# A change to a kernel

A Trainium2 kernel in Tile. Each change is traced through the code before it is run; then its result is given, and at the end why.

## The inputs

From the reference program:

~~~python
D_MODEL = 1024
BATCH = 1
SEQ = 1024
DEPTH = 1
DA_HEADS = 4
DA_QK_DIM = 64
DA_V_DIM = 2 * DA_QK_DIM
DA_QK_WIDTH = DA_HEADS * 2 * DA_QK_DIM
DA_WIDTH = DA_HEADS * DA_V_DIM
DN_HEADS = 4
DN_K_DIM = 128
DN_V_DIM = 128
DN_WIDTH = DN_HEADS * DN_V_DIM
DN_QKV_WIDTH = DN_HEADS * (2 * DN_K_DIM + DN_V_DIM)
CONV_WIDTH = 4
CHUNK = 64
MIX_WIDTH = DA_WIDTH + DN_WIDTH
D_FF = 4 * D_MODEL
Q_BLOCK = 128
EPS = 1e-6
IN_WIDTH = 2 * DA_QK_WIDTH + DA_WIDTH + DN_QKV_WIDTH + DN_WIDTH + 2 * DN_HEADS
SPLIT_1 = DA_QK_WIDTH
SPLIT_2 = SPLIT_1 + DA_QK_WIDTH
SPLIT_3 = SPLIT_2 + DA_WIDTH
SPLIT_4 = SPLIT_3 + DN_QKV_WIDTH
SPLIT_5 = SPLIT_4 + DN_WIDTH
SPLIT_6 = SPLIT_5 + DN_HEADS
kernel_name = "hymba_diffattn_gdn_sqrelu"
_drawn_inputs = setup_inputs
def setup_inputs(seed: int = 0) -> dict:
    key = jax.random.key(seed)
    ks = jax.random.split(key, 20)
    f32 = jnp.float32
    nrm = lambda k, shape, s: jax.random.normal(k, shape, f32) * s
    dt = jnp.exp(jax.random.uniform(ks[12], (DEPTH, DN_HEADS), f32, math.log(1e-3), math.log(1e-1)))
    return {
        "x": jax.random.normal(ks[0], (BATCH, SEQ, D_MODEL), f32),
        "norm1_w": 1.0 + nrm(ks[1], (DEPTH, D_MODEL), 0.02),
        "w_in": nrm(ks[2], (DEPTH, D_MODEL, IN_WIDTH), D_MODEL ** -0.5),
        "lambda_q1": nrm(ks[3], (DEPTH, DA_QK_DIM), 0.1),
        "lambda_k1": nrm(ks[4], (DEPTH, DA_QK_DIM), 0.1),
        "lambda_q2": nrm(ks[5], (DEPTH, DA_QK_DIM), 0.1),
        "lambda_k2": nrm(ks[6], (DEPTH, DA_QK_DIM), 0.1),
        "q_norm_w": 1.0 + nrm(ks[7], (DEPTH, DA_QK_DIM), 0.02),
        "k_norm_w": 1.0 + nrm(ks[8], (DEPTH, DA_QK_DIM), 0.02),
        "da_out_norm_w": 1.0 + nrm(ks[9], (DEPTH, DA_V_DIM), 0.02),
        "conv_w": nrm(ks[10], (DEPTH, CONV_WIDTH, DN_QKV_WIDTH), CONV_WIDTH ** -0.5),
        "A_log": jnp.log(jax.random.uniform(ks[11], (DEPTH, DN_HEADS), f32, 1.0, 16.0)),
        "dt_bias": dt + jnp.log(-jnp.expm1(-dt)),
        "dn_out_norm_w": 1.0 + nrm(ks[13], (DEPTH, DN_V_DIM), 0.02),
        "w_out": nrm(ks[14], (DEPTH, MIX_WIDTH, D_MODEL), MIX_WIDTH ** -0.5),
        "norm2_w": 1.0 + nrm(ks[15], (DEPTH, D_MODEL), 0.02),
        "w_up": nrm(ks[16], (DEPTH, D_MODEL, D_FF), D_MODEL ** -0.5),
        "w_down": nrm(ks[17], (DEPTH, D_FF, D_MODEL), D_FF ** -0.5),
    }
def setup_inputs(seed=0):
    import zlib
    import numpy as np
    out = dict(_drawn_inputs(seed))
    spreads = {}
    factors = {'lambda_q1': 4.156,
     'lambda_k1': 3.019,
     'lambda_q2': 8.0,
     'q_norm_w': 5.334,
     'k_norm_w': 5.876,
     'da_out_norm_w': 5.063,
     'dn_out_norm_w': 7.342,
     'norm2_w': 3.504}
    for name, (base, spread) in spreads.items():
        noise = np.random.default_rng([zlib.crc32(name.encode()), seed]).standard_normal(out[name].shape)
        drawn = base * np.exp(spread * noise) if base else spread * noise
        out[name] = __import__('jax').numpy.asarray(drawn.astype(out[name].dtype))
    for name, factor in factors.items():
        out[name] = (out[name] * factor).astype(out[name].dtype)
    return out
~~~

## The kernel

This version passes the check below. Parts that the changes do not touch are left out, as marked.

~~~python
import math
from contextlib import ExitStack
import concourse.bass as bass
import concourse.tile as tile
from concourse import mybir
from concourse.masks import make_identity
from concourse._compat import with_exitstack
F32 = mybir.dt.float32
F32R = mybir.dt.float32r
BF16 = mybir.dt.bfloat16
AF = mybir.ActivationFunctionType
ALU = mybir.AluOpType
AX = mybir.AxisListType
PSUM = bass.MemoryType.PSUM
DRAM = bass.MemoryType.DRAM
P = 128
SEQ = 1024
DM = 1024
KB = DM // P
NT = SEQ // P
HEADS = 4
DQK = 64
FF = 4096
EPS = 1e-6
LAM_INIT = 0.8 - 0.6 * math.exp(0.0)
UC = 260
NORM_START = 12000.0
INVERSES = 650.0
BEGIN = -8400.0
BEFORE = dict(P=BEGIN + 2000.0)
SCAN_START = 24000.0
AHEAD = 3
MODES = 270.0
SLACK = 300.0
PE_SLACK = 500.0
class Task:
    def __init__(self, prio, gen, group):
        self.prio, self.gen, self.group = prio, gen, group
        self.done, self.ready, self.want, self.issued = None, 0.0, None, None
class Interleave:
    HOP = 180.0
    def __init__(self, now):
        self.now = self.t = self.clock = now
        self.free = dict.fromkeys("SVGP", now)
        self.held, self.streams, self.tasks, self.count, self.open = {}, [], [], 0, {}
    def add(self, prio, gen, delay=0.0, res=None):
        self.streams.append([prio, self.count, gen, self.now + delay, res])
# ... lines 48 to 52 left out
    def task(self, prio, gen, group=None):
        self.count += 1
        x = Task((prio, self.count), gen, group)
        x.ready = self.t + self.HOP
        self.open[group] = self.open.get(group, 0) + 1
        self.tasks.append(x)
        self.go_on(x)
        return x
# ... lines 61 to 73 left out
    def starts(self):
        found = []
        for x in self.tasks:
# ... lines 77 to 79 left out
            else:
                t = self.at(x.want)
                if t is not None:
                    found.append((max(x.ready, t, self.clock), x, t))
        return found
    def step(self, to):
        while True:
# ... lines 87 to 92 left out
            if isinstance(x.want, tuple):
# ... lines 94 to 98 left out
                x.ready = max(x.ready, self.t + self.HOP)
# ... lines 100 to 105 left out
    def hold(self, res, until=1e12):
        self.held[res] = until
    def leave(self, res):
        self.held[res] = self.t + self.HOP
    def first(self, name):
        both = ("qsc", "rsc") if name == "sc" else [(name, i) for i in range(2)]
        return min(both, key=lambda x: self.held.get(x, 0.0))
    def bank(self, name, at=0.0):
        yield at, [name]
# ... lines 115 to 127 stand in the diff
        while self.streams or self.tasks:
            event = self.step(self.now)
            if event is None and not self.streams:
                break
            at = [self.at(x[3]) for x in self.streams]
            at = [1e12 if t is None else max(t, self.until(x[4])) for t, x in zip(at, self.streams)]
            i = next((i for m in (PE_SLACK, 0.0) for i, t in enumerate(at) if t <= self.now - m), None)
            if i is None:
                nxt = min([*at, 1e12 if event is None else event])
# ... lines 137 to 145 left out
def act(n, accum=False):
    return "S", 55.0 + 0.83 * n + (280.0 if accum else 0.0)
def vec(n, extra=0.0):
    return "V", 68.0 + 1.045 * n + extra
def powr(n):
    return "G", 400.0 + 158.0 * n
def load(latency=2500.0):
    return "P", 480.0, latency
STORE = "G", 590.0, 4200.0
def when(f):
    return lambda: -1e12 if f() else None
# ... lines 157 to 163 left out
):
    nc = tc.nc
    V, S, G, T = nc.vector, nc.scalar, nc.gpsimd, nc.tensor
# ... lines 167 to 171 left out
    dram = ctx.enter_context(tc.tile_pool(name="dram", bufs=1, space=DRAM))
    hpool = ctx.enter_context(tc.tile_pool(name="hpool", bufs=1))
    wctx = ctx.enter_context(ExitStack())
    wpool = wctx.enter_context(tc.tile_pool(name="wpool", bufs=1, side="right"))
# ... lines 176 to 184 left out
        pool, shape, dt, bufs = FORMS[tag]
# ... lines 186 to 190 left out
    for tag in ("wraw", "wL0", 0, 1, 2, "wL1", "padL", "wH0", "nss", "nr", "nrt", 3, "wH1", "padH"):
        if tag in FORMS:
            ahead[tag] = laid(tag)
        elif tag in range(4):
            smalls.append((wpool, whpool)[tag // 3].tile([P, 32], F32, name=f"small{tag}"))
        else:
            (wpool if tag == "padL" else whpool).tile([P, 8 if tag == "padL" else 80], F32, name=tag)
    zg_d = dram.tile([NT, P, 512], F32, name="zg_d")
    park_d = dram.tile([HEADS, NT, P, 5, P], F32, name="park_d")
    mixn_d = dram.tile([NT, P, 512], F32, name="mixn_d")
    mixa_d = dram.tile([NT, P, 256], F32, name="mixa_d")
# ... lines 202 to 208 stand in the diff
    ud = {i: dram.tile([FF // 512, P, 2, 512], F32, name=f"ud{i}") for i in range(1, 8)}
    hH = hpool.tile([P, KB, SEQ], F32R, name="hH")
    hL = hpool.tile([P, KB, SEQ], F32R, name="hL")
    def load_unit(src, k0=0, nk=KB):
        width = src.shape[-1]
        wh, wl = staged("wH"), staged("wL")
# ... lines 215 to 217 left out
        for k in range(0, nk, st):
            raw = laid("wraw")[:, :st * width].rearrange("p (k c) -> p k c", k=st)
            nc.sync.dma_start(raw, src[:, k0 + k:k0 + k + st, :])
            S.copy(wh[:, k:k + st, :], raw)
            V.tensor_tensor(wl[:, k:k + st, :], raw, wh[:, k:k + st, :].bitcast(F32), ALU.subtract)
# ... lines 223 to 228 left out
    def nat(ps, tb, w, c0, c1, k0=0, nk=KB):
# ... lines 230 to 244 left out
    def rstd(o, ss, scale, eps, pool, tag, n):
        t = pool.tile([P, n], F32, tag=tag, name=tag) if pool else laid(tag)
        V.tensor_scalar(t, ss, scale, eps, ALU.mult, ALU.add)
        G.tensor_tensor(o, t, neghalf[:, :n], ALU.pow)
# ... lines 249 to 263 left out
    pj = pctx.enter_context(tc.tile_pool(name="pj", bufs=2, space=PSUM))
    p1ctx = ctx.enter_context(ExitStack())
    ph = p1ctx.enter_context(tc.tile_pool(name="ph", bufs=2, space=PSUM, side="right"))
    pm = p1ctx.enter_context(tc.tile_pool(name="pm", bufs=2, space=PSUM, side="right"))
    pt_ = p1ctx.enter_context(tc.tile_pool(name="pt_", bufs=2, space=PSUM, side="right"))
    spctx = ExitStack()
    sp = spctx.enter_context(tc.tile_pool(name="sp", bufs=1, reuse_waits="tile"))
    gpctx = ExitStack()
    gp = gpctx.enter_context(tc.tile_pool(name="gp", bufs=1))
    n1ctx = ExitStack()
    n1 = n1ctx.enter_context(tc.tile_pool(name="n1", bufs=1, side="right"))
    ab = const.tile([P, NT, 8], F32, name="ab")
    def z_unit():
        ops = [staged(t).rearrange("p (k c) -> p k c", k=KB) for t in ("wH", "wL")]
        raws = []
        for k in range(0, KB, 2):
            raw = n1.tile([P, 2 * UC], F32, tag="wraw", name="wraw", bufs=8)
# ... lines 281 to 286 left out
    def load_xT(tb, parts=1):
# ... lines 288 to 317 left out
        ps = pool.tile([P, 512], F32, tag=tag, name="ps_z")
# ... lines 319 to 328 left out
        ps = pool.tile([P, 512], F32, tag=tag, name="ps_z")
# ... lines 330 to 334 left out
    def z_gate(tb, u, ps, raw=False):
# ... lines 336 to 359 left out
    def z_square(tb):
        ss = n1.tile([P, 1], F32, tag="nss", name="nss", bufs=4)
        S.activation(xts[tb], xts[tb], AF.Square, accum_out=ss)
# ... lines 363 to 368 left out
        S.activation(diags[tb], ident, AF.Copy, scale=roots[tb])
    def z_spread(tb):
        ps = pm.tile([P, 512], F32, tag="pm", name="ps_r")
# ... lines 372 to 406 left out
    with tc.manual_schedule(engines={T.engine, V.engine, S.engine, G.engine}):
# ... lines 408 to 436 left out
        parts = z_scale_parts(3)
# ... lines 438 to 443 left out
        pools = {3: (pj, "pj"), 4: (ph, "ph"), 5: (pt_, "pt"), 6: (pj, "pj"), 7: (ph, "ph")}
# ... lines 445 to 454 left out
        for tb in range(3, NT):
            for u in range(2):
                nxt, at = spread_at.get((tb, u), (None, 0))
                z[tb, u] = z_mm(tb, u, *pools[tb], nxt, at)
                if nxt is not None:
                    parts = z_scale_parts(nxt)
# ... lines 461 to 488 left out
    rows = gp.tile([50, P], F32, name="rows")
# ... lines 490 to 494 left out
    ps = ph.tile([P, 512], F32, tag="ph", name="ps_pv")
# ... lines 496 to 507 left out
    V.tensor_reduce(lams, lamp, axis=AX.X, op=ALU.add)
# ... lines 509 to 515 left out
    cidx = lambda h, c: 8 * h + c
    hc = lambda t: t.rearrange("p (h c) -> p h c", h=4)
    v4 = lambda t: t.rearrange("p (c d) -> p c d", d=P)
# ... lines 519 to 526 left out
    S.activation(hc(beta), bv, AF.Exp, scale=-1.0)
# ... lines 528 to 536 left out
    S.activation(e, au, AF.Exp, scale=-1.0)
# ... lines 538 to 555 left out
    ps = ph.tile([P, 512], F32, tag="ph", name="ps_g")
# ... lines 557 to 574 left out
    def ta(name, bufs, dt=F32):
        return sa.tile([P, 512], dt, tag=name, name=name, bufs=bufs)
    ssq, ssk, rq, bp, kds, vsc = smalls + [sp.tile([P, 32], F32, name=n) for n in ("kds", "vsc")]
# ... lines 578 to 626 left out
    def cols4(t, h, hf):
        return t[:, 8 * h + 4 * hf:8 * h + 4 * hf + 4]
# ... lines 629 to 632 left out
    def transposed(src):
        ps = pt_.tile([P, 512], F32, tag="pt", name="ps_t")
        for c in range(4):
            T.transpose(ps[:, c * P:(c + 1) * P], src[:, c * P:(c + 1) * P], ident)
        return ps
    def gram(l, r):
        ps = pm.tile([P, 512], F32, tag="pm", name="ps_m")
        for c in range(4):
            cs = slice(c * P, (c + 1) * P)
# ... lines 642 to 645 left out
        for hf in range(2):
# ... lines 647 to 672 left out
    for h, hf, y, th in skew(dn_proj(1)):
# ... lines 674 to 676 left out
        ps = transposed(k2)
        psm = gram(k2, k2)
        kn = ta("kn", 2)
# ... lines 680 to 690 left out
        for c in range(4):
            i = cidx(h, 4 * hf + c)
            cs = slice(c * P, (c + 1) * P)
# ... lines 694 to 707 left out
    def horner(hs, hf):
        pb, z = {}, {}
        for h in hs:
            gb = gbs[h]
            for b in range(4):
                bs = slice(32 * b, 32 * b + 32)
                p0 = 32 * h + 8 * b + 4 * hf
                nc.sync.dma_start(v4(gb[bs, :])[:, :, bs], fsg_d[p0:p0 + 4, :].rearrange("c (r k) -> r c k", k=32))
            z[h] = sp.tile([P, 512], F32, tag="lw", name="W", bufs=10)
            V.transpose(z[h], gb)
        for h in hs:
# ... lines 719 to 723 left out
            V.tensor_tensor(v4(pb[h])[:, :, 0:96], v4(ps)[:, :, 0:96], bc_mask(blk)[:, :, 0:96], ALU.mult)
        for m in (96, 64, 32):
            for h in hs:
# ... lines 727 to 730 left out
                zv, pv4 = v4(z[h])[0:m, :, P - m:P], v4(ps)[0:m, :, 0:m]
                if m == 96:
                    V.tensor_tensor(zv, zv, pv4, ALU.subtract)
                else:
                    S.activation(zv, pv4, AF.Copy, scale=-1.0)
        for h in hs:
            V.tensor_tensor(v4(z[h]), v4(z[h]), bc_col(cols4(vsc, h, hf)), ALU.mult)
            W[h, hf] = z[h]
    V.reciprocal(rvs, vsc)
    V.tensor_tensor(neg_eg, neg_eg, rvs, ALU.mult)
    inverse = invert()
    for h, hf, q2 in skew(dn_proj(0)):
# ... lines 743 to 755 stand in the diff
            cs = slice(c * P, (c + 1) * P)
            V.scalar_tensor_tensor(qk[:, cs], psm[:, cs], bp[:, i:i + 1], dts[h, hf][:, cs], ALU.mult, ALU.mult)
        park(h, hf, 4, qk)
        next(inverse, None)
    for _ in inverse:
        pass
    heads = [((h, h + 1), hf) for hf in range(2) for h in (0, 2)]
    for h, hf, v2 in skew(dn_proj(2)):
        vs = ta("kn", 2)
        V.transpose(vs, v2)
        put_blocks(park_d[h, 4 * hf:4 * hf + 4, :, 2, :].rearrange("c p d -> (c p) d"), vs)
        if hf == 0:
            horner(*heads.pop(0))
# ... lines 769 to 775 left out
    pB = s2ctx.enter_context(tc.tile_pool(name="pB", bufs=1, space=PSUM, **left))
# ... lines 777 to 783 left out
    sr = dctx.enter_context(tc.tile_pool(name="sr", bufs=1, **right))
    sdctx = ExitStack()
    sd = sdctx.enter_context(tc.tile_pool(name="sd", bufs=1, **right))
    px = qctx.enter_context(tc.tile_pool(name="px", bufs=1, space=PSUM, **right))
    scctx = ctx.enter_context(ExitStack())
    qsc = scctx.enter_context(tc.tile_pool(name="qsc", bufs=1, space=PSUM, **right))
    flow = Interleave(BEGIN)
    flow.free.update(BEFORE)
# ... lines 792 to 795 left out
    def bank_tile(pool, res, name):
        return pool.tile([P, 512], F32, tag=f"{res[0]}{res[1]}", name=name)
    state = dict(scan=False, proj=False, attn=False, free=False, out=False, o1=0, o2=0, gates=0, begun=0, units=0,
                 rows=0, started=0, popped=0, valued=0, first=False, op=0)
    pools, T_ops = {}, []
    tctx, tpctx = ExitStack(), ExitStack()
    HF = (slice(0, 64), slice(64, 128))
    TR = 110.0
    def fp32(n):
# ... lines 805 to 814 stand in the diff
    def plan(gate, srcs, make):
        job = dict(gate=gate, make=make, n=len(srcs), ready=[])
        jobs.append(job)
        pieces.extend(srcs)
        return job
    def plan_unit(gate, src, k0=0, nk=KB):
# ... lines 821 to 828 left out
    def weight_loads():
        for i, src in enumerate(pieces):
            yield when(lambda i=i: rounds[0] > i - 2)
            t = laid("wraw")[:, :512].rearrange("p (k c) -> p k c", k=src.shape[1])
            yield load(0.0)
            nc.sync.dma_start(t, src)
            landings.append((t, flow.t + 4500.0))
    def weight_rounds():
        i = 0
        for job in jobs:
            yield when(job["gate"])
            for hi, lo in job["make"](job):
                yield lambda i=i: landings[i][1] if len(landings) > i else None
                raw = landings[i][0]
                yield act(512, )
                S.copy(hi, raw)
                yield vec(512)
                V.tensor_tensor(lo, raw, hi.bitcast(F32), ALU.subtract)
                job["ready"].append(flow.t + flow.HOP)
                i += 1
                rounds[0] = i
    def scan():
# ... lines 851 to 862 left out
                rr[h] = sb.tile([P, P], F32, tag="sr", name="sr", bufs=4)
# ... lines 864 to 879 left out
        loads = flow.task(2, chunk_loads(0))
        for c in range(NT):
# ... lines 882 to 891 left out
            if c > 1:
                yield when(lambda: state["o2"] >= c - 1), None
            for h in range(HEADS):
# ... lines 895 to 898 left out
            if c + 1 < NT:
                loads = flow.task(2, chunk_loads(c + 1))
            yield t, None
            Sold = dict(St)
            for h in range(HEADS):
                yy[h] = y4[:, h * P:(h + 1) * P]
                if c < NT - 1:
                    T.matmul(PA[h], pk[:, h, 1, :], yy[h], start=True, stop=True)
            if c < NT - 1:
# ... lines 908 to 910 left out
            if c < NT - 1:
                yield t, None
    ends = {}
    def scan_out(c, Sold, yy):
        pkb, zg = {}, {}
        def chunk_loads():
            yield when(lambda: state["o2"] >= c)
            for h in range(HEADS):
                pkb[h] = sb.tile([P, 2, P], F32, tag="pkb", name="pkb", bufs=5)
                yield load(4800.0)
                nc.sync.dma_start(pkb[h], park_d[h, c, :, 3:5, :])
        def gate_load():
            yield when(lambda: state["gates"] >= c)
            zg[0] = sb.tile([P, 512], F32, tag="zgt", name="zgt", bufs=1)
            yield load(4800.0)
            nc.sync.dma_start(zg[0], zg_d[c])
        loads, gates = flow.task(2, chunk_loads()), flow.task(3, gate_load())
        yield loads, "pB"
        oc = sb.tile([P, 512], F32, tag="oc", name="oc", bufs=2)
        if c > 0:
            o1 = pB.tile([P, 512], F32, tag="pB", name="ps_o1")
            for h in range(HEADS):
                T.matmul(o1[:, h * P:(h + 1) * P], pkb[h][:, 0, :], Sold[h], start=True, stop=True)
            flow.hold("pB")
            flow.pe(4 * fp32(P))
            def decayed():
                yield vec(512)
                V.tensor_tensor(v4(oc), v4(o1), bc_col(eg[:, c::8]), ALU.mult)
                flow.leave("pB")
            t = flow.task(1, decayed())
            state["o1"] += 1
            yield t, "pB"
        else:
            state["o1"] += 1
        o2 = pB.tile([P, 512], F32, tag="pB", name="ps_o2")
        for h in range(HEADS):
            T.matmul(o2[:, h * P:(h + 1) * P], pkb[h][:, 1, :], yy[h], start=True, stop=True)
        flow.hold("pB")
        flow.pe(4 * fp32(P))
        state["o2"] += 1
        def finished():
# ... lines 952 to 954 left out
            else:
                yield act(512)
                S.copy(oc, o2)
            flow.leave("pB")
            if c > 0:
                yield ends[c - 1]
# ... lines 961 to 966 stand in the diff
            f = sb.tile([P, 4], F32, tag="of", name="of", bufs=2)
            yield from root(f, so, 1.0 / P, sb, "oft", 4)
            yield vec(4)
            V.tensor_tensor(f, f, rq[:, c::8], ALU.mult)
            yield gates
            zgt = zg[0]
            for h in range(HEADS):
# ... lines 974 to 981 left out
            if c == NT - 1:
                s2ctx.close()
                spctx.close()
                mp = ctx.enter_context(tc.tile_pool(name="mp", bufs=1, **left))
                pools["mp"] = mp
                for tb in tiles:
                    accs[tb] = row_tile("acc")
                pools["a2"] = bctx.enter_context(tc.tile_pool(name="a2", bufs=1, **left))
                pools["be"] = bctx.enter_context(tc.tile_pool(name="be", bufs=2, **left))
                pools["rsc"] = scctx.enter_context(tc.tile_pool(name="rsc", bufs=1, space=PSUM, **right))
                state["scan"] = True
        ends[c] = flow.task(3, finished())
    def row_tile(name):
        return pools["mp"].tile([P, DM], F32, tag="row", name=name, bufs=8)
    xs_at = {}
    def x_loads():
        yield when(lambda: state["scan"])
        for tb in tiles:
# ... lines 1000 to 1006 stand in the diff
        return "pj", state["bank"]
    state.update(bank=1)
    negq = {h: (smalls[0], smalls[3])[h // 2][:, h % 2 * 16:h % 2 * 16 + 16] for h in range(HEADS)}
# ... lines 1010 to 1016 stand in the diff
        state["chains"] += 1
        yield vec(32)
        pT = small("pT")
        V.transpose(pT, parts.pop((kind, h))[0])
# ... lines 1021 to 1033 stand in the diff
        else:
            for m in range(2):
                yield load(2500.0)
                nc.sync.dma_start(L[64 * m:64 * m + 64].rearrange("p (a t) -> p a t", a=2),
                                  ss_d[i].rearrange("(m a p t) -> m p a t", m=2, a=2, t=16)[m])
            yield vec(16)
            V.tensor_tensor(rs, L[:, 0:16], L[:, 16:32], ALU.add)
        rr = small("rr", 16)
        yield from root(rr, rs, 1.0 / DQK, sr, "rt", 16, 2)
        if kind == 0:
            yield vec(16)
            V.tensor_scalar(negq[h], rr, -1.0, None, ALU.mult)
            roots_at[h] = flow.t + flow.HOP
        else:
            yield STORE
            nc.gpsimd.dma_start(rk_d[h].rearrange("m (p t) -> (m p) t", t=16), rr)
            yield None
            roots_at[4 + h] = flow.t
        state["chains"] -= 1
    def stored_half(kind, h, hf, a):
        yield STORE
        nc.gpsimd.dma_start(qk_d[4 * kind + h][:, 512 * hf:512 * hf + 512], a)
        yield None
        state["rows"] -= 1
        kept_at[kind, h, hf] = flow.t
    def squares(kind, h, hf, r, ps, first):
        if first:
            yield NORM_START
        yield when(lambda: state["rows"] < 3)
        state["rows"] += 1
        yield act(512)
        a = sd.tile([P, 512], F32, tag="a", name="qk", bufs=3)
        S.activation(a, ps, AF.Copy, scale=qw if kind == 0 else kw)
        flow.task(1, stored_half(kind, h, hf, a), "sd")
        yield act(512)
        S.activation(ps, ps, AF.Square)
        yield vec(512, 25)
        tq = sd.tile([P, 512], F32, tag="tq", name="tq", bufs=1)
        V.transpose(tq, ps)
        flow.leave(r)
        yield vec(512)
        part = parts.setdefault((kind, h), [None, 0])
        if part[0] is None:
            part[0] = small("part")
        V.tensor_reduce(part[0][:, 16 * hf:16 * hf + 16], tq.rearrange("p (b i) -> p b i", i=32), axis=AX.X, op=ALU.add)
# ... lines 1079 to 1084 stand in the diff
        yield act(512)
        a = sd.tile([P, 512], F32, tag="a", name="v", bufs=3)
        S.copy(a, ps)
        flow.leave(r)
        yield STORE
        nc.gpsimd.dma_start(v_d[:, :, tb, :].rearrange("h t e -> t h e"), a.rearrange("p (h e) -> p h e", h=HEADS))
        yield None
        state["rows"] -= 1
        v_kept.add(tb)
    v_kept = set()
    state.update(chains=0)
    def da_units():
        i = 0
        def taken():
            state["units"] += 2
        def spent(n):
            flow.pe(3 * n * fp32r(512) + (INVERSES if state["units"] < 4 else 0.0))
        for kind, g in STEPS:
            state["begun"] = i
            if kind == 2:
                ja, jb = jobs[i], jobs[i + 1]
                for j in range(0, NT, 2):
                    rs = [turn_bank() for _ in range(2)]
                    ps = []
                    for half in range(2):
                        job = (ja, jb)[half]
                        wh, wl = job["w"] if job["ready"] else (None, None)
                        for x in range(2):
                            tb = j + x
                            sl = slice(tb * P, (tb + 1) * P)
                            yield piece_ready(job, 0), rs[x] if half == 0 else None
                            if half == 0:
                                flow.hold(rs[x])
# ... lines 1118 to 1127 left out
                            if half == 1:
                                flow.task(1, v_row(tb, rs[x], ps[x]), "sd")
                                taken()
                        if half == 0 and j == NT - 2:
# ... lines 1132 to 1136 left out
            for hl, hf in ((0, 1), (1, 1), (0, 0), (1, 0)) if last else ((0, 0), (0, 1), (1, 0), (1, 1)):
                sl = slice(512 * hf, 512 * hf + 512)
                cs = slice(hl * P, (hl + 1) * P)
# ... lines 1140 to 1144 left out
                for k in range(KB):
                    T.matmul(ps, wh[:, k, cs], hH[:, k, sl], start=(k == 0), stop=False)
                    T.matmul(ps, wh[:, k, cs], hL[:, k, sl], start=False, stop=False)
                    T.matmul(ps, wl[:, k, cs], hH[:, k, sl], start=False, stop=(k == KB - 1))
# ... lines 1149 to 1151 left out
                flow.task(1, squares(kind, 2 * g + hl, hf, r, ps, state["units"] == 0), "sd")
                taken()
                if last and hl == 1:
                    over.update(range(4 * hf, 4 * hf + 4))
            i += 1
        yield when(lambda: not flow.open["sd"]), None
# ... lines 1158 to 1161 left out
        pools["ax"] = dctx.enter_context(tc.tile_pool(name="ax", bufs=1, **right))
        def weights():
            yield load(4700.0)
            nc.sync.dma_start(w2b0[0], norm2_w.partition_broadcast(P))
            state["w2b0"] = True
        flow.task(3, weights(), "att")
        state["proj"] = True
    w2b0 = []
    state.update(w2b0=False)
    heads, values_of = {}, {}
    def head_loads(h, pool, gate, value_gate):
        yield when(gate)
# ... lines 1174 to 1193 stand in the diff
        vt = pools[pool].tile([P, NT, P], F32, tag="vt", name="vt")
        step = NT if h else 2
        for i in range(0, NT, step):
            yield when(lambda: v_kept.issuperset(range(i, i + step)))
            yield load(6300.0 if step == NT else 3500.0)
            nc.sync.dma_start(vt[:, i:i + step], v_d[h][:, i:i + step])
            yield None
            values_of[h] = vt, i + step
    queries = {}
    def query_loads():
# ... lines 1204 to 1210 stand in the diff
        yield flow.t
        raw = qa[:, 1].bitcast(F32)
        yield act(P)
        S.copy(qa[:, 0], raw)
        yield vec(P)
        V.tensor_tensor(qa[:, 1], raw, qa[:, 0].bitcast(F32), ALU.subtract)
        queries[u] = qa, flow.t + flow.HOP
    order = [(0, t) for t in range(NT)] + [(1, t) for t in range(NT)]
    order += [(h, t) for t in reversed(range(NT)) for h in (2, 3)]
    ready = []
    def scores():
        asked, group, holders, joins = [0], [], ([], []), set()
        def open_unit(u):
            h, tb = order[u]
            KS = heads[h]
# ... lines 1226 to 1231 left out
            mx = ap.tile([P, 2, 2], F32, tag="mx", name="mx", bufs=4)
            bi = mx[:, 2 - npc]
            freed = []
            for m in range(2):
                asked[0] += 1
                later = state["scan"] and asked[0] % 3 == 0
                pe.append((pools["be"] if later else ae).tile([P, SEQ], F32, tag="pexp", name="pexp"))
                held = holders[later]
                held.append((u, m))
                before = held[-1 - (2 if later else 4)] if len(held) > (2 if later else 4) else None
                freed.append(when(lambda x=before: x is None or (x[0] in joins if x[1] else state["popped"] > x[0])))
            exps, entry = [], [h, tb, pe[0], None, None]
            def expo(m):
                e = pe[m][:, :n]
                yield act(n, True)
                S.activation(e, e, AF.Exp, scale=negq[h][:, 8 * m + tb:8 * m + tb + 1], bias=bi[:, m:m + 1],
                             accum_out=ssum[:, m:m + 1])
            def piece(pc, sc, name):
                cs = slice(pc * pl, pc * pl + pl)
# ... lines 1251 to 1275 left out
            def products(pc, name):
                sc = pools["rsc"] if name == "rsc" else qsc
                sc = sc.tile([P, 2, 512], F32, tag="sc", name="ps_sc")
                cs = slice(pc * pl, pc * pl + pl)
# ... lines 1280 to 1300 left out
        while u < len(order):
# ... lines 1302 to 1318 left out
            names = sorted(("qsc", "rsc"), key=lambda x: flow.held.get(x, 0.0))
# ... lines 1320 to 1326 left out
            elif u < len(order) and order[u][1] < 4 and flow.held.get(names[1], 0.0) <= flow.now and fits(u, flow.now):
# ... lines 1328 to 1330 left out
                products(0, names[1])
            closed()
    def values():
        outs = []
        for u in range(len(order)):
            yield lambda: ready[0][4].done if ready else None, None
# ... lines 1337 to 1343 stand in the diff
            ats = []
            for g in range(0, tb + 1, 4):
                r = yield from flow.bank("px")
                ng = min(4, tb + 1 - g)
                pt = bank_tile(px, r, "ps_at")
# ... lines 1349 to 1354 left out
                at = ap.tile([P, 512], F32, tag="at", name="at", bufs=2)
                def copied(r=r, at=at, pt=pt, ng=ng):
                    yield act(ng * P)
                    S.copy(at[:, :ng * P], pt[:, :ng * P])
                    flow.leave(r)
                ats.append((at, flow.task(1, copied(), "att")))
            yield when(lambda: h in values_of and values_of[h][1] > tb), None
            vt = values_of[h][0]
            r = yield from flow.bank("px", at=ats[0][1])
            po = bank_tile(px, r, "ps_o")
# ... lines 1365 to 1371 left out
            def put_out(u=u, h=h, tb=tb, r=r, po=po, ri=ri):
# ... lines 1373 to 1384 left out
                sq = ap.tile([P, P], F32, tag="osq2", name="osq2", bufs=1)
# ... lines 1386 to 1409 left out
    tiles = list(reversed(range(NT)))
    landed, hns, rows_of, rows_got, loads = {}, {}, {}, {}, []
    stored = {}
    state.update(rows_due=0)
# ... lines 1414 to 1442 left out
    def turn_last():
# ... lines 1444 to 1466 left out
        pools["tp"] = tp = tpctx.enter_context(tc.tile_pool(name="tp", bufs=1, **left))
        for i in range(3):
            T_ops.append([tp.tile([P, 4, 512], F32R, tag=f"T{i}{x}", name=f"T{i}{x}") for x in "hl"])
        pools["uz"] = tpctx.enter_context(tc.tile_pool(name="uz", bufs=1, **left))
        pools["te"] = te = tctx.enter_context(tc.tile_pool(name="te", bufs=1, **left))
        pools["w2b"] = te.tile([P, DM], F32, name="w2b1")
# ... lines 1473 to 1482 left out
    state.update(closing=False, w2b=False)
    def outproj():
# ... lines 1485 to 1507 left out
        def norm2(tb, pos, after):
# ... lines 1509 to 1513 left out
            early = not state["closing"]
# ... lines 1515 to 1517 left out
            ss = laid("nss")
# ... lines 1519 to 1569 left out
        banks["X1"] = qctx.enter_context(tc.tile_pool(name="pl", bufs=1, space=PSUM, **left)).tile(
# ... lines 1571 to 1575 left out
    state.update(back=0)
# ... lines 1577 to 1579 left out
    def turn_a(hn, d):
# ... lines 1581 to 1584 left out
        for i in range(2):
# ... lines 1586 to 1590 left out
            def taken(i=i, r=r, ps=ps):
                psv = ps.rearrange("p (k t) -> p k t", k=4)
                ks = slice(4 * i, 4 * i + 4)
                yield act(512)
                S.copy(keep[:, i], psv)
                yield act(512)
                S.copy(hH[:, ks, sl], psv)
                yield vec(512)
                V.tensor_tensor(hL[:, ks, sl], psv, hH[:, ks, sl].bitcast(F32), ALU.subtract)
                flow.leave(r)
                if i == 1:
                    normed_at[d] = flow.t + flow.HOP
            ts.append(flow.task(1, taken()))
        state["back"] += 1
    def turn_b(hn, d):
# ... lines 1606 to 1608 left out
        for i in range(2):
# ... lines 1610 to 1614 left out
            def taken(i=i, r=r, p=p):
                yield act(512)
                S.copy(hn[i], p)
                flow.leave(r)
# ... lines 1619 to 1656 left out
            t = row_tile("raw").rearrange("p (k c) -> p k c", k=4)
# ... lines 1658 to 1677 left out
    def prod_up(ps, op, p, h, start, stop):
        cs = slice(p * P, p * P + P)
# ... lines 1680 to 1688 left out
        yield max(normed_at[d] for d in range(4)), None
# ... lines 1690 to 1711 left out
    state.update(second=False)
    def read_first():
        a0 = pools["uz"].tile([P, 2, 512], F32, tag="ua0", name="ua0")
        yield act(1024)
        S.copy(a0, banks["X0"])
# ... lines 1717 to 1721 left out
        S.activation(a0, a0, AF.Square)
        yield load(0.0)
        nc.sync.dma_start(ud[1][0], a0)
        u[0] = {"a": a0}
    def act2(t, src=None):
        S.activation(t, t if src is None else src, AF.Relu)
        S.activation(t, t, AF.Square)
    pools["ap"] = ap
    NJ = 0
    for kind, g in STEPS:
        for k0 in (0, 4) if kind == 2 else (0,):
            gate = lambda i=NJ: state["begun"] >= i - 1
            if kind == 2:
                plan_unit(gate, w_v, k0, 4)
            else:
                plan_unit(gate, w_units[2 * kind + g])
            NJ += 1
    for i, (k0, n) in enumerate(((4, 0), (4, 1), (0, 0), (0, 1))):
        plan_unit(lambda i=i: state["begun"] >= 5 + i, w_halves[n], k0, 4)
    plan_first(lambda: state["first"], 0)
    plan_first(lambda: state["second"] and state["out"], 1)
    flow.add(0, scan())
    flow.add(2, values())
    flow.add(3, scores())
# ... lines 1746 to 1751 stand in the diff
    flow.task(3, mix_loads())
    flow.task(3, feed())
    flow.task(1, query_loads(), "att")
    flow.task(2, head_loads(0, "ap", lambda: 4 in roots_at, lambda: True), "att")
    flow.task(3, head_loads(1, "a2", lambda: state["scan"] and 5 in roots_at,
                            lambda: True), "att")
    flow.task(2, head_loads(2, "ap", lambda: 6 in roots_at and state["started"] >= NT, lambda: state["valued"] >= NT),
              "att")
    flow.task(2, head_loads(3, "a2", lambda: 7 in roots_at and state["started"] >= 2 * NT,
                            lambda: state["valued"] >= 2 * NT), "att")
# ... lines 1762 to 1769 left out
    octx.enter_context(tc.tile_pool(name="pad", bufs=1, **right)).tile([P, 40], F32, name="pad")
    op_ = octx.enter_context(tc.tile_pool(name="op", bufs=1, **right))
    uctx = ctx.enter_context(ExitStack())
    for name, cx, tags in (("ur0", tpctx, []), ("up1", uctx, ["b", "s4"]), ("up0", uctx, ["ud", "c", "s3"])):
        pool = cx.enter_context(tc.tile_pool(name=name, bufs=1, **left))
        ups.update((tag, pool) for tag in tags)
        if not tags:
            ur0 = pool.tile([P, 4, 512], F32, name="ur0")
    ups["ua0"] = pools["uz"]
    X = [banks["X0"], banks["X1"]]
    Y, Z = banks["Y"], banks["Z"]
    H_OPS.update({6: T_ops[0], 7: T_ops[1], 4: T_ops[2]})
    NG = FF // 512
    CH = {1: "a", 2: "b", 5: "c", 6: "c", 3: "b", 7: "c", 4: "d"}
    WS = {5: ("c", "c", "d", ALU.add), 6: ("c", "c", "a", ALU.subtract), 3: ("b", "b", "c", ALU.subtract),
# ... lines 1785 to 1792 left out
                t = row_tile("raw").rearrange("p (k c) -> p k c", k=4)
# ... lines 1794 to 1810 left out
    early = {}
# ... lines 1812 to 1814 left out
    def rounded(g, i):
        early[g, i] = [op_.tile([P, 4, 256], F32R, tag="op", name="op", bufs=5) for _ in range(2)]
# ... lines 1817 to 1820 left out
    def held(stage, tbs=range(4)):
# ... lines 1822 to 1925 left out
    W_AT = dict(a=(0, lo), b=(0, hi), d=(1, hi), c=(1, lo))
    halves = [(kg, i, s) for kg in range(NK) for i in (1, 5, 6, 3, 7, 2, 4) for s in range(2)]
    def dn_raw(kg, n, s):
        h, cs = W_AT[n]
# ... lines 1930 to 1949 left out
    def down(kg, wd, i, flip, n, out, start, stop):
# ... lines 1951 to 1953 left out
        def leave(t):
            tb = t + (4 if half == 0 else 0)
            o = accs[tb][:, ns]
            V.tensor_tensor(o, o, bank[t], ALU.add)
            if kg == NK - 1 and i in (2, 3, 7, 4):
                nc.sync.dma_start(out2[tb * P:(tb + 1) * P, ns], o)
        for s in range(2):
# ... lines 1961 to 1963 left out
            raw = urs[max(m - 1, 0) % 4]
# ... lines 1965 to 1991 left out
    pools["uc"] = tpctx.enter_context(tc.tile_pool(name="uc", bufs=1, **left))
# ... lines 1993 to 2060 left out
~~~

## The check

Each version is built for the chip and then run in the instruction-level simulator with its race detector on. The run must end, and the outputs must be finite and agree with the reference within bounds. A version can fail by a data race, a semaphore race, a deadlock, NaN or inf, wrong values, a read of memory that it has not written, or a refusal by the build. The simulator fills memory that was never written with NaN and refuses most reads of bytes that still belong to an earlier tile. Tile gives a tile its slot at its first write; tiles of one tag take their slots in the order in which the code first writes them, while other ready work may be reordered; a deadlock over slots is found when the kernel is built.

## Change 1, to the kernel above

~~~diff
--- before.py
+++ after.py
@@ -115,13 +115,6 @@
         res = self.first(name)
         self.held[res] = 1e12
         return res
-    def taken(self, name):
-        while True:
-            yield lambda: self.until([name]) if self.until([name]) < 1e11 else None
-            if self.until([name]) <= self.t:
-                res = self.first(name)
-                self.held[res] = 1e12
-                return res
     def until(self, res):
         return self.held.get(self.first(res[0]) if isinstance(res, list) else res, 0.0)
     def run(self):
@@ -202,7 +195,7 @@
     fsx_d = dram.tile([P, 1024], F32, name="fsx_d")
     fsg_d = dram.tile([P, 1024], F32, name="fsg_d")
     qk_d = [dram.tile([P, SEQ], F32, name=f"qk_d{i}") for i in range(2 * HEADS)]
-    ss_d = [dram.tile([4 * SEQ], F32, name=f"ss_d{i}") for i in range(2 * HEADS)]
+    ss_d = [dram.tile([4 * SEQ], F32, name=f"ss_d{i}") for i in range(3 * HEADS)]
     rk_d = [dram.tile([2, SEQ], F32, name=f"rk_d{i}") for i in range(HEADS)]
     v_d = dram.tile([HEADS, P, NT, P], F32, name="v_d")
     acc_d = dram.tile([NT, P, DM], F32, name="acc_d")
@@ -743,13 +736,7 @@
         k2 = ta("kr", 2)
         nc.sync.dma_start(v4(k2), park_d[h, 4 * hf:4 * hf + 4, :, 0, :].rearrange("c p d -> p c d"))
         park(h, hf, 3, q2)
-        ps = transposed(q2)
         psm = gram(k2, q2)
-        sq = ta("kn", 2)
-        for c in range(4):
-            i = cidx(h, 4 * hf + c)
-            S.activation(sq[:, c * P:(c + 1) * P], ps[:, c * P:(c + 1) * P], AF.Square, accum_out=ssq[:, i:i + 1])
-        rstd(cols4(rq, h, hf), cols4(ssq, h, hf), float(P), EPS * P, sp, "rqt", 4)
         qk = ta("qk", 2)
         for c in range(4):
             i = cidx(h, 4 * hf + c)
@@ -805,10 +792,10 @@
         return max(2.0 * n / 2.4, 106.7) * 2.0 + 5.0
     def fp32r(n):
         return max(n / 2.4 + 13.3, 112.0)
-    def root(o, ss, scale, pool, tag, n, bufs=1):
+    def root(o, ss, scale, pool, tag, n, bufs=1, eps=EPS):
         yield vec(n)
         t = pool.tile([P, n], F32, tag=tag, name=tag, bufs=bufs) if pool else laid(tag)
-        V.tensor_scalar(t, ss, scale, EPS, ALU.mult, ALU.add)
+        V.tensor_scalar(t, ss, scale, eps, ALU.mult, ALU.add)
         yield powr(n)
         G.tensor_tensor(o, t, neghalf[:, :n], ALU.pow)
     pieces, jobs, landings, rounds = [], [], [], [0]
@@ -961,6 +948,7 @@
             so = sb.tile([P, 4], F32, tag="so", name="so", bufs=2)
             osq = sb.tile([P, P], F32, tag="osq", name="osq", bufs=1)
             for h in range(HEADS):
+                yield lambda: roots_at.get(8 + h)
                 i = cidx(h, c)
                 yield act(P, True)
                 S.activation(osq, oc[:, h * P:(h + 1) * P], AF.Square, scale=rq[:, i:i + 1], accum_out=so[:, h:h + 1])
@@ -1000,7 +988,7 @@
             yield load(5300.0)
             nc.sync.dma_start(accs[tb], x2[tb * P:(tb + 1) * P, :])
             xs_at[tb] = flow.t + flow.HOP
-            yield flow.t + 700.0
+            yield flow.t + 3000.0
     accs, over = {}, set()
     def turn_bank():
         state["bank"] = 1 - state["bank"]
@@ -1010,7 +998,7 @@
     parts, roots_at, kept_at = {}, {}, {}
     STEPS = ((1, 0), (0, 0), (2, 0), (1, 1), (0, 1))
     def small(tag, n=32):
-        return sr.tile([P, n], F32, tag=tag, name=tag, bufs=2)
+        return sr.tile([P, n], F32, tag=tag, name=tag, bufs=4 if tag == "part" else 2)
     def chain(kind, h):
         i = 4 * kind + h
         yield when(lambda: state["chains"] < 2)
@@ -1021,13 +1009,20 @@
         yield STORE
         nc.gpsimd.dma_start(ss_d[i].rearrange("(p t) -> p t", t=32), pT)
         L, rs = small("L"), small("rs", 16)
-        if kind == 0:
+        if kind != 1:
             for ti in range(4):
                 yield load(2500.0)
                 nc.sync.dma_start(L[32 * ti:32 * ti + 32], ss_d[i].rearrange("(x i t) -> x i t", i=4, t=32)[:, ti])
             yield vec(32)
-            Lt = small("Lt")
+            Lt = pT
             V.transpose(Lt, L)
+            if kind == 2:
+                yield vec(32)
+                V.tensor_reduce(rs[:, 0:NT], Lt.rearrange("p (a b) -> p b a", a=4), axis=AX.X, op=ALU.add)
+                yield from root(rq[:, 8 * h:8 * h + 8], rs[:, 0:NT], float(P), sr, "rt", NT, 2, EPS * P)
+                roots_at[8 + h] = flow.t + flow.HOP
+                state["chains"] -= 1
+                return
             lv = Lt.rearrange("p (m a b) -> p m a b", m=2, a=2)
             yield vec(16)
             V.tensor_tensor(rs.rearrange("p (m b) -> p m b", m=2), lv[:, :, 0], lv[:, :, 1], ALU.add)
@@ -1079,6 +1074,30 @@
         part[1] += 1
         if part[1] == 2:
             flow.task(2, chain(kind, h), "att")
+    def delta_squares():
+        yield NORM_START
+        for i in range(2 * HEADS):
+            h, hf = i // 2, i % 2
+            yield when(lambda: state["rows"] < 2)
+            state["rows"] += 1
+            a = sd.tile([P, 512], F32, tag="a", name="dq", bufs=3)
+            yield load(5000.0)
+            nc.sync.dma_start(v4(a), park_d[h, 4 * hf:4 * hf + 4, :, 3, :].rearrange("c p d -> p c d"))
+            yield act(512)
+            S.activation(a, a, AF.Square)
+            yield vec(512, 25)
+            tq = sd.tile([P, 512], F32, tag="tq", name="tq", bufs=1)
+            V.transpose(tq, a)
+            yield None
+            state["rows"] -= 1
+            yield vec(512)
+            if hf == 0:
+                part = small("part")
+            V.tensor_reduce(part[:, 16 * hf:16 * hf + 16], tq.rearrange("p (b i) -> p b i", i=32), axis=AX.X,
+                            op=ALU.add)
+            if hf:
+                parts[2, h] = [part, 2]
+                flow.task(2, chain(2, h), "att")
     def v_row(tb, r, ps):
         yield when(lambda: state["rows"] < 3)
         state["rows"] += 1
@@ -1174,20 +1193,29 @@
         KS = [pools[pool].tile([P, SEQ], F32R, tag=f"KS{s}", name=f"KS{s}") for s in range(2)]
         raw, rk = KS[1].bitcast(F32), KS[0].bitcast(F32)
         for m in range(2):
-            yield load(5200.0)
+            yield load(7000.0)
             nc.sync.dma_start(rk[HF[m]], rk_d[h][m].partition_broadcast(64))
-        yield load(5200.0)
+        yield load(7500.0)
         nc.sync.dma_start(raw, qk_d[4 + h])
         for cs in (slice(0, 512), slice(512, SEQ)):
-            r = yield from flow.taken("px")
-            ps = bank_tile(px, r, "ps_k")
+            yield when(lambda: state["proj"] or state["rows"] < 3)
+            early = not state["proj"]
+            if early:
+                state["rows"] += 1
+                flow.open["sd"] += 1
+                t = sd.tile([P, 512], F32, tag="a", name="kr", bufs=3)
+            else:
+                t = pools["ax"].tile([P, 512], F32, tag="mx", name="kr", bufs=2)
             yield vec(512)
-            V.tensor_tensor(ps, raw[:, cs], rk[:, cs], ALU.mult)
+            V.tensor_tensor(t, raw[:, cs], rk[:, cs], ALU.mult)
             yield act(512)
-            S.copy(KS[0][:, cs], ps)
+            S.copy(KS[0][:, cs], t)
             yield vec(512)
-            V.tensor_tensor(KS[1][:, cs], ps, KS[0][:, cs].bitcast(F32), ALU.subtract)
-            flow.leave(r)
+            V.tensor_tensor(KS[1][:, cs], t, KS[0][:, cs].bitcast(F32), ALU.subtract)
+            if early:
+                yield None
+                state["rows"] -= 1
+                flow.open["sd"] -= 1
         yield flow.t
         heads[h] = KS
         yield when(value_gate)
@@ -1204,7 +1232,7 @@
         for u, (h, tb) in enumerate(order):
             yield when(lambda: state["started"] > u - 2 and (0, h, tb // 4) in kept_at)
             qa = ap.tile([P, 2, P], F32R, tag="qa", name="qa", bufs=3)
-            yield load(2800.0)
+            yield load(3800.0)
             nc.sync.dma_start(qa[:, 1].bitcast(F32), qk_d[h][:, tb * P:(tb + 1) * P])
             flow.task(1, query_split(u, qa), "att")
     def query_split(u, qa):
@@ -1337,7 +1365,7 @@
             h, tb, pe, ri, _t = ready[0]
             got = None
             if h >= 2 and tb not in rows_of:
-                yield when(lambda: "ax" in pools and len(rows_of) + state["rows_due"] <= 1
+                yield when(lambda: "ax" in pools and 3 in heads and len(rows_of) + state["rows_due"] <= 1
                            and stored.get(tb) == 2), None
                 rows_of[tb] = pools["ax"].tile([P, 512], F32, tag="mx", name="mx", bufs=2)
                 got = rows_got[tb] = flow.task(2, blocks(rows_of[tb][:, 0:256], mixa_d[tb]), "att")
@@ -1746,6 +1774,7 @@
     flow.add(4, da_units())
     flow.add(1.5, turn_last())
     flow.add(5, outproj())
+    flow.task(2, delta_squares(), "sd")
     flow.task(4, weight_loads())
     flow.task(4, weight_rounds())
     flow.task(5, x_loads())
~~~

### Trace

1. Inventory, in diff order.
 - `Interleave.taken` is removed. `ss_d` grows from 8 to 12 DRAM tiles.
 - The phase-one q loop loses `transposed(q2)`, `sq`, the four Square accumulations into `ssq`, and the `rstd` into `rq`.
 - `root` gains a last argument `eps`.
 - `finished` gains a wait on `roots_at.get(8 + h)` before reading `rq`.
 - The `x_loads` pace goes from 700 to 3000.
 - Tag "part" goes from 2 to 4 slots, and `Lt` becomes `pT`.
 - `chain` gains a kind 2 that writes `rq`. New task `delta_squares` uses tags "a", "tq" and "part".
 - `head_loads` swaps its "px" PSUM bank for an SBUF tile `kr`, in `sd` tag "a" or `ax` tag "mx".
 - Load latencies change, `values` also waits for `3 in heads`, and `delta_squares` is started in group "sd".

2. `taken` removed: are callers left? The printed caller was `yield from flow.taken("px")`, now gone. The remaining printed "px" users call `flow.bank`. The `taken` functions inside `da_units`, `turn_a` and `turn_b` are local names. No printed caller remains.

3. `ssq` is no longer written in phase one; is it read? `ssq` is `smalls[0]`, and `negq` uses `smalls[0]` and `smalls[3]` as destinations, written by `V.tensor_scalar(negq[h], rr, ...)` before `expo` reads them. The qk loop reads `bp`, `psm` and `dts`, not `rq`. The remaining printed `rq` reads are both in `finished`.

4. Does the new sum give the same `rq`? The old code transposed `q2` per chunk and summed squares along the free axis, so `q2` is [d, c*128+t]. The new load uses `"c p d -> p c d"` on plane 3, the form with which `k2` is read back from plane 0. The body of `park` is left out; the same plane is read by `scan_out` as a stationary operand with d on partitions, which fits.
 - After the 32x32 transpose, tq[32B+i, 32b+j] = a[32B+j, 32b+i]^2.
 - The reduction over j gives part[32B+i, 16hf+b], the sum over d block B for token 512hf+32b+i.
 - pT[32B+col, i] holds token 32col+i. Flat row r = 32B+col goes to `ss_d`.
 - Loading with r = 4x+ti gives B = x//8 and col = 4(x%8)+ti.
 - Lt[32ti+t, x] is therefore token 128(x%8)+32ti+t, block B. First x=0: chunk 0, block 0. Middle x=13: chunk 5, block 1. Last x=31: chunk 7, block 3.
 - `"p (a b) -> p b a"` with a=4 sums the four blocks for each chunk, giving 8 columns, stored at `rq[:, 8*h:8*h+8]`, which is `cidx(h, c)`.

 Scale `float(P)` and eps `EPS * P` equal the old `rstd` arguments. Positions in the `root` call match `(o, ss, scale, pool, tag, n, bufs, eps)`.

5. `chain` indices: i = 8+h reaches 11, and `ss_d` has 12. `parts[2, h] = [part, 2]` is what `parts.pop((kind, h))[0]` expects. Is reusing `pT` as `Lt` safe? The store reads `pT`, the load of L reads the bytes stored, and `V.transpose(Lt, L)` follows L, so the overwrite comes after the store. `chains < 2` keeps at most two `pT`, `L` and `rs` live, and kind 2 decrements before `return`. Space in `sr`: two more "part" tiles add 256 bytes per partition, and two `Lt` tiles remove 256.

6. Is `rq` written before `finished` reads it? The loop waits for all four heads before the multiply by `rq[:, c::8]`. `roots_at[8 + h]` is set only after the GpSimd pow is issued. The tile write and read are tracked by address, so no race follows.

7. Tag "a" has three slots. `squares` and `v_row` enter at rows<3, `delta_squares` at rows<2, and `kr` at rows<3. Each increments directly after its test. Delta gives back its count after the transpose, the last access to `a`; `kr` gives it back after the subtraction. At most three tiles are outstanding, so the pool suffices.

8. Can `sd` close under a late `kr`? `early` takes `flow.open["sd"] += 1` with no yield after the test, and `da_units` waits on `not flow.open["sd"]`. Once `proj` is true, `pools["ax"]` exists. The closing lines 1158 to 1161 are left out.

9. `ax` tag "mx": `kr` and `rows_of` share two slots. `3 in heads` keeps `rows_of` until the last `kr` is finished. Does `heads[3]` depend on `values`? Its gate is `7 in roots_at and started >= 2*NT`, and `heads[h] = KS` precedes the `valued` gate. Scores of heads 0 and 1 do not need `rows_of`. No cycle.

10. `kr` arithmetic: rk is `KS[0]` and raw is `KS[1]`. The product goes to t, `KS[0]` takes the copy, and `KS[1]` takes t minus it. Each column half is overwritten only after it was read. All operands are SBUF from partition 0, legal for VectorE and ScalarE.

11. Tag "tq" has one slot. After `V.transpose(tq, a)` delta has `yield None` before its reduction, so a `squares` transpose at priority 1 may be issued between. On a strictly fixed Vector order, that second tq would wait for a reduction behind it. Where ready work may be reordered, the reduction goes first and the slot frees. Whether this part runs under `manual_schedule` lies in lines left out; the printed block covers only the norm phase.

12. Tag "oc" has two slots. `finished(0)` now waits for head 3. Delta starts at 12000, and eight serial halves of over 5000 put its end past 52000, plus a chain. The scan starts at 24000, and `scan_out(2)` could issue its oc write before `finished(0)` has issued its reads. With reordering, the reductions, chains and square sums depend on no oc slot and proceed, so oc 0 is freed. With a fixed Vector order they would sit behind the blocked write. The pacing at lines 882 to 891 is left out.

13. "part" with four slots: delta holds one, the last step opens two, and chains waiting for `chains < 2` hold others. A chain of kind 0 or 2 passes in roughly 13 to 15 us and a head in `da_units` takes about 11, so a backlog is likely small; the dependence on order is that of step 11.

14. Weighing. Layout, scale, indices, legality and gates all close. No race, unwritten read or value error was found. The riskiest new access is `finished` reading `rq`, closed by `yield lambda: roots_at.get(8 + h)`. The remaining risk is a slot deadlock over "oc" or "tq" if the Vector order is fixed here, which the printed lines do not establish. The forecast is a pass, with deadlock as the main alternative.

Verdict before the run: it passes the check (chance of passing: 62 in 100).

### Result

The version deadlocked.

~~~text
DeadlockException: Deadlock detected!
Tile tq_3054 (needed by I-3055, InstStreamTranspose from kernel.py::1090) is waiting for a slot of tag 'tq' (without tag= or offset=, a tile's tag is its name) of pool 'sd' (bufs=1); all of that tag's slots are held by tq_3047.
Tile wraw_3090 (needed by I-3113, InstDMACopy from kernel.py::821) is waiting for a slot of tag 'wraw' (without tag= or offset=, a tile's tag is its name) of pool 'wpool' (bufs=2); all of that tag's slots are held by wraw_3016, wraw_3039.
If the tiles on a line above must be live at the same time, raise bufs= for their tag or give some of them another tag.
  line 2085, in kernel: with _tile.TileContext(nc, schedule_with_timeline_sim=True) as tc:
~~~

## Trying a fix

`tq_3054`, needed by I-3055, is the tile of line 1090, `V.transpose(tq, a)` in `delta_squares`. The one slot is held by `tq_3047`, which must be a `squares` tile, since delta reduces each of its own first. Step 11 saw only the opposite order. `squares` yields `vec(512)` between transpose and reduction; delta's transpose entered there, ahead of the reduction that frees the slot. VectorE's order is evidently fixed. The added task set this off. `wraw_3090` (I-3113) likely waits on subtractions behind it. A repair must issue each transpose with its reduction, in both tasks; this takes no space. Step 12 names the same slip for "oc": the write of chunk c must follow the reads of `finished(c - 2)`, which now wait for delta, so `scan_out` needs that wait.

~~~diff
--- before.py
+++ after.py
@@ -914,4 +914,6 @@
         loads, gates = flow.task(2, chunk_loads()), flow.task(3, gate_load())
         yield loads, "pB"
+        if c > 1:
+            yield ends[c - 2], "pB"
         oc = sb.tile([P, 512], F32, tag="oc", name="oc", bufs=2)
         if c > 0:
@@ -1063,9 +1065,8 @@
         yield act(512)
         S.activation(ps, ps, AF.Square)
-        yield vec(512, 25)
+        yield vec(1024, 93)
         tq = sd.tile([P, 512], F32, tag="tq", name="tq", bufs=1)
         V.transpose(tq, ps)
         flow.leave(r)
-        yield vec(512)
         part = parts.setdefault((kind, h), [None, 0])
         if part[0] is None:
@@ -1086,14 +1087,13 @@
             yield act(512)
             S.activation(a, a, AF.Square)
-            yield vec(512, 25)
+            yield vec(1024, 93)
             tq = sd.tile([P, 512], F32, tag="tq", name="tq", bufs=1)
             V.transpose(tq, a)
-            yield None
-            state["rows"] -= 1
-            yield vec(512)
             if hf == 0:
                 part = small("part")
             V.tensor_reduce(part[:, 16 * hf:16 * hf + 16], tq.rearrange("p (b i) -> p b i", i=32), axis=AX.X,
                             op=ALU.add)
+            yield None
+            state["rows"] -= 1
             if hf:
                 parts[2, h] = [part, 2]
~~~

No yield remains between a tq transpose and its reduction, so a later tq write always stands behind the reduction that frees the slot. The oc wait leaves at most two tiles open, and `ends[c - 2]` exists by then, because the loads wait for `o2 >= c`. No byte is added. Risks are a stalled scan meeting a gate in left-out lines, a backlog on the four "part" slots, and another fault hidden behind the first; a pass is somewhat more likely. Chance of passing: 60 in 100.

The patched version passed the check.

The pass confirms the tq repair: it cures the fault, though the patched version was not run on a chip. Given up is the freedom to place other Vector work between a transpose and its reduction, and "a" in delta is given back later. By the model's time the bank in `squares` is likely given back later too, but the lines that set `flow.t` are left out. The try's "must" is too strong: a state that keeps the other task out between the transpose and its reduction would also be a repair. The "oc" hunk was tested only together with the rest, so its need is not proven; it guesses at the pacing in lines 882 to 891.

## Why change 1 failed

The rule is in the check's own text: a tile gets its slot at its first write. Tile's release of a tile waits for every instruction that accesses it, so the slot stays held until the reduction has read tq. That the Vector order was not rearranged around the block is inferred from the message, since a reduction free to go first would have freed the slot.

Before the change only `squares` tasks used tq. They share priority 1, are queued by `(prio, self.count)`, and are started one projection apart, which likely kept each transpose next to its reduction.

On a chip. The build stops while the instructions are being ordered, so no program exists and nothing reaches a chip.

The trace in hindsight. Step 11 reached the right tag and then dismissed it with "Where ready work may be reordered, the reduction goes first and the slot frees". That freedom for Vector was assumed; the allowance that ready work may be reordered promises no rescue. Asking of both users "what stops the other here?" finds nothing: `rows` guards tag "a" only, and no printed state guarded tq.

Step 14 then ranked this below a pass, though two independent tasks sharing one slot across a yield was the strongest finding.

Step 12's second suspicion, the two "oc" slots, was not what the message reported; whether it would have deadlocked alone was not run. The patched version removes it: `yield ends[c - 2], "pB"` comes before the third oc tile.

To carry over. When a change adds a task that uses a tag already in use, check every yield between the first write and the last access of a tile in each task, and count the tiles that can be open at once. If a first write beyond the tag's `bufs` can be queued ahead of the access that frees a slot, on the same engine in a fixed order, or ahead of work that this access depends on, on that work's engine in a fixed order, it is a deadlock.
